# A change to a kernel

A Trainium2 kernel in Tile. Each change is traced through the code before it is run; then its result is given, and at the end why.

## The inputs

From the reference program:

~~~python
D_MODEL = 1024
BATCH = 1
SEQ = 2048
DEPTH = 1
CTX_LEN = 256
GRID_W = 64
EPS = 1e-6
NEG_INF = -1e30
GDN_HEADS = 4
GDN_DK = 128
GDN_DV = 128
GDN_QKV = GDN_HEADS * (2 * GDN_DK + GDN_DV)
GDN_WIDTH = GDN_HEADS * GDN_DV
SHORT_CONV = 5
CHUNK = 64
ATT_HEADS = 8
ATT_KV_HEADS = 2
ATT_GROUP = ATT_HEADS // ATT_KV_HEADS
ATT_HD = 64
ATT_WIDTH = ATT_HEADS * ATT_HD
ATT_KV_WIDTH = ATT_KV_HEADS * ATT_HD
WINDOW = 128
ATT_BLOCK = 128
ROPE_BASE = 10000.0
AXIS_DIM = ATT_HD // 2
STATE_SIZES = (GDN_QKV, 2 * GDN_HEADS, 2 * GDN_HEADS, ATT_KV_WIDTH, ATT_KV_WIDTH)
REST_SIZES = (GDN_WIDTH, ATT_WIDTH, ATT_WIDTH, D_MODEL, D_MODEL)
N_STATE = GDN_QKV + 4 * GDN_HEADS + 2 * ATT_KV_WIDTH
N_IN = N_STATE + GDN_WIDTH + 2 * ATT_WIDTH + 2 * D_MODEL
kernel_name = 'hybrid_gdn_swa_prefix_dit'
_drawn_inputs = setup_inputs
def setup_inputs(seed: int = 0) -> dict:
    key = jax.random.key(seed)
    ks = jax.random.split(key, 18)
    f32 = jnp.float32
    def nrm(k, shape, s):
        return jax.random.normal(k, shape, f32) * s
    x = nrm(ks[0], (BATCH, SEQ, D_MODEL), 1.0)
    c = nrm(ks[1], (BATCH, D_MODEL), 1.0)
    ctx = nrm(ks[2], (BATCH, CTX_LEN, D_MODEL), 1.0)
    c_ctx = nrm(ks[3], (D_MODEL,), 1.0)
    norm_w = 1.0 + nrm(ks[4], (DEPTH, D_MODEL), 0.02)
    w_mod = nrm(ks[5], (DEPTH, D_MODEL, 3 * D_MODEL), 0.5 * D_MODEL ** -0.5)
    b_mod = nrm(ks[6], (DEPTH, 3 * D_MODEL), 0.01)
    w_in = nrm(ks[7], (DEPTH, D_MODEL, N_IN), D_MODEL ** -0.5)
    conv_w = nrm(ks[8], (DEPTH, SHORT_CONV, GDN_QKV), SHORT_CONV ** -0.5)
    a_log = jnp.log(jax.random.uniform(ks[9], (DEPTH, 2, GDN_HEADS), f32, 1.0, 16.0))
    dt = jnp.exp(jax.random.uniform(ks[10], (DEPTH, 2, GDN_HEADS), f32, math.log(1e-3), math.log(1e-1)))
    dt_bias = dt + jnp.log(-jnp.expm1(-dt))
    gdn_norm_w = 1.0 + nrm(ks[11], (DEPTH, GDN_DV), 0.02)
    q_norm_w = 1.0 + nrm(ks[12], (DEPTH, ATT_HD), 0.02)
    k_norm_w = 1.0 + nrm(ks[13], (DEPTH, ATT_HD), 0.02)
    sink = nrm(ks[14], (DEPTH, ATT_HEADS), 0.5)
    w_proj_a = nrm(ks[15], (DEPTH, GDN_WIDTH, D_MODEL), GDN_WIDTH ** -0.5)
    w_proj_b = nrm(ks[16], (DEPTH, ATT_WIDTH, D_MODEL), ATT_WIDTH ** -0.5)
    w_out = nrm(ks[17], (DEPTH, D_MODEL, D_MODEL), D_MODEL ** -0.5)
    return {'x': x, 'c': c, 'ctx': ctx, 'c_ctx': c_ctx, 'norm_w': norm_w, 'w_mod': w_mod,
            'b_mod': b_mod, 'w_in': w_in, 'conv_w': conv_w, 'a_log': a_log, 'dt_bias': dt_bias,
            'gdn_norm_w': gdn_norm_w, 'q_norm_w': q_norm_w, 'k_norm_w': k_norm_w, 'sink': sink,
            'w_proj_a': w_proj_a, 'w_proj_b': w_proj_b, 'w_out': w_out}
def setup_inputs(seed=0):
    import zlib
    import numpy as np
    out = dict(_drawn_inputs(seed))
    spreads = {}
    factors = {'ctx': 7.737,
     'c_ctx': 3.769,
     'norm_w': 8.0,
     'b_mod': 8.0,
     'a_log': 3.843,
     'gdn_norm_w': 8.0,
     'q_norm_w': 8.0,
     'k_norm_w': 8.0,
     'sink': 8.0}
    for name, (base, spread) in spreads.items():
        noise = np.random.default_rng([zlib.crc32(name.encode()), seed]).standard_normal(out[name].shape)
        drawn = base * np.exp(spread * noise) if base else spread * noise
        out[name] = jnp.asarray(drawn.astype(out[name].dtype))
    for name, factor in factors.items():
        out[name] = (out[name] * factor).astype(out[name].dtype)
    return out
~~~

## The kernel

This version passes the check below. Parts that the changes do not touch are left out, as marked.

~~~python
from contextlib import ExitStack
import numpy as np
import concourse.bass as bass
import concourse.tile as tile
from concourse import mybir
F32 = mybir.dt.float32
F32R = mybir.dt.float32r
BF16 = mybir.dt.bfloat16
AF = mybir.ActivationFunctionType
ALU = mybir.AluOpType
AX = mybir.AxisListType
PSUM = bass.MemoryType.PSUM
DRAM = bass.MemoryType.DRAM
L, LC, D = 2048, 256, 1024
KT = D // 128
NB, NCB = L // 128, LC // 128
NC = NB + NCB
H = 4
EPS = 1e-6
C_ST, C_QB = 1536, 2320
C_ZA, C_ZB, C_GA, C_GB = 1808, 2832, 3344, 4368
NST = 272
def f32(ap):
    return ap.bitcast(F32)
def hybrid(tc, ins, out, dbg=None, upto=9):
    nc = tc.nc
    V, S, G, T = nc.vector, nc.scalar, nc.gpsimd, nc.tensor
    ctx = ExitStack()
    with ctx:
        _hybrid(ctx, tc, nc, V, S, G, T, ins, out, dbg, upto)
def _hybrid(ctx, tc, nc, V, S, G, T, ins, out, dbg, upto):
    dma = nc.sync.dma_start
    adma = nc.scalar.dma_start
    dram = ctx.enter_context(tc.tile_pool(name="dram", bufs=1, space=DRAM))
    cst = ctx.enter_context(tc.tile_pool(name="cst", bufs=1))
    pers = ctx.enter_context(tc.tile_pool(name="pers", bufs=1))
    def dscr(name, shape, dt=F32):
        return dram.tile(shape, dt, name=name)
    def mem(tag):
        if dbg is not None:
            print("MEM", tag, tile.free_sbuf_bytes_per_partition(tc))
    def dump(name, t):
        if dbg is not None and name in dbg:
            dma(dbg[name], t)
    ident = cst.tile([128, 128], F32, name="ident")
    dma(ident, ins["k_mats"][0])
    identr = cst.tile([128, 128], F32R, name="identr")
    V.tensor_copy(identr, ident)
    w_in = ins["w_in"][0]
    expo = cst.tile([128, 2], F32, name="expo")
    V.memset(expo[:, 0:1], -0.5)
    V.memset(expo[:, 1:2], 0.5)
    def rsq(o, x, j=0):
        G.tensor_tensor(o, x, expo[:, j:j + 1].to_broadcast(list(x.shape)), op=ALU.pow)
    cst2 = ctx.enter_context(tc.tile_pool(name="cst2", bufs=1))
    mats = cst2.tile([128, 5, 128], F32, name="mats")
    dma(mats, ins["k_mats"][1:6].rearrange("m p c -> p m c"))
    le, ge, gt, lt, ones = (mats[:, j] for j in range(5))
    modA = pers.tile([128, KT, 2], F32, name="modA")
    modB = pers.tile([128, KT, 2], F32, name="modB")
    silc = pers.tile([128, KT, 2], F32, name="silc")
    bg = pers.tile([128, NC, 16], F32, name="bg")
    rstd = pers.tile([128, NC], F32, name="rstd")
    beta = pers.tile([128, NC, 8], F32, name="beta")
    g = pers.tile([128, NC, 8], F32, name="g")
    ghi = pers.tile([128, NC, 8], F32R, name="ghi")
    glo = pers.tile([128, NC, 8], F32R, name="glo")
# ... lines 68 to 80 left out
    Xsp = [many(f"Xsp{d}_", NC, [H, 2, 64, 64]) for d in range(2)]
    gsp = dscr("gsp", [1, D])
    osp = many("osp", NB, [128, H * 128])
    zasp = many("zasp", 4, [4, 128, 512])
    zbsp = many("zbsp", 4, [4, 128, 512])
    gasp = many("gasp", 4, [8, 128, 512])
    gbsp = many("gbsp", 4, [8, 128, 512])
    ysp = many("ysp", 4, [128, KT, 512])
    yasp = many("yasp", 4, [4, 128, 512])
    ybsp = many("ybsp", 4, [4, 128, 512])
    hpools = []
    def hpool(name, groups):
        p = tc.tile_pool(name=name, bufs=1, side="right", reuse_waits="tile")
        hpools.append(p)
        p_ = p.__enter__()
        for gi in groups:
            n = LC if gi == 4 else 512
            hh[gi] = p_.tile([128, KT, n], F32R, name=f"hh{gi}", tag=f"hh{gi}")
            hl[gi] = p_.tile([128, KT, n], F32R, name=f"hl{gi}", tag=f"hl{gi}")
        return p_
    hh, hl = {}, {}
    hA = hpool("hA", [0, 1])
    hpool("hB", [2])
    pst = {"left": None, "right": None, "n": 0}
    def psum_phase(side, **banks):
        if pst[side]:
            pst[side][0].__exit__(None, None, None)
            pst[side] = None
        if banks:
            pst["n"] += 1
            pool = tc.tile_pool(name=f"ps{pst['n']}", bufs=1, space=PSUM, side=side, reuse_waits="tile")
            pst[side] = (pool, pool.__enter__(), banks)
            for tag, n in banks.items():
                pst[side][1].tile([128, 1024 if tag == "sc" else 512], F32, name=f"{tag}_", tag=tag, bufs=n)
    def psum(tag, shape, dt=F32, name=None):
        _, p, banks = pst["left" if tag in pst["left"][2] else "right"]
        return p.tile(shape, dt, name=name or tag, tag=tag, bufs=banks[tag])
    def acc(shape, dt=F32, name="acc"):
        return psum("acc", shape, dt, name)
    psum_phase("left", acc=4)
    psum_phase("right", hps=2, kt=1, dps=1)
    def hsrc(c):
        if c < NCB:
            return hh[4][:, :, c * 128:c * 128 + 128], hl[4][:, :, c * 128:c * 128 + 128]
        b = c - NCB
        o = (b % 4) * 128
        return hh[b // 4][:, :, o:o + 128], hl[b // 4][:, :, o:o + 128]
    def scalars1(pool):
        al = pool.tile([128, 8], F32, name="al")
        dtb = pool.tile([128, 8], F32, name="dtb")
        dma(al, ins["a_log"].rearrange("o d h -> o (d h)").to_broadcast([128, 8]))
        dma(dtb, ins["dt_bias"].rearrange("o d h -> o (d h)").to_broadcast([128, 8]))
        S.activation(al, al, AF.Exp)
        V.tensor_scalar(al, al, -1.0, None, op0=ALU.mult)
        sh = [128, NC, 8]
        S.activation(beta, bg[:, :, 0:8], AF.Exp, scale=-1.0)
        V.tensor_scalar(beta, beta, 1.0, None, op0=ALU.add)
        V.reciprocal(beta, beta)
        xx = pool.tile(sh, F32, name="spx")
        V.tensor_tensor(xx, bg[:, :, 8:16], dtb.unsqueeze(1).to_broadcast(sh), op=ALU.add)
        e = pool.tile(sh, F32, name="spe")
        S.activation(e, xx, AF.Abs)
        S.activation(e, e, AF.Exp, scale=-1.0)
        d = pool.tile(sh, F32, name="spd")
        V.tensor_scalar(d, e, 2.0, None, op0=ALU.add)
        V.reciprocal(d, d)
        V.tensor_tensor(e, e, d, op=ALU.mult)
        V.tensor_tensor(d, e, e, op=ALU.mult)
        p = pool.tile(sh, F32, name="spp")
        V.memset(p, 1.0 / 17)
        for n in range(15, 0, -2):
            V.tensor_tensor(p, p, d, op=ALU.mult)
            V.tensor_scalar(p, p, 1.0 / n, None, op0=ALU.add)
        V.tensor_tensor(p, p, e, op=ALU.mult)
        V.tensor_scalar(xx, xx, 0.0, None, op0=ALU.max)
        V.scalar_tensor_tensor(p, p, 2.0, xx, op0=ALU.mult, op1=ALU.add)
        V.tensor_tensor(g, p, al.unsqueeze(1).to_broadcast(sh), op=ALU.mult)
        V.tensor_copy(ghi, g)
        V.tensor_tensor(glo, g, f32(ghi), op=ALU.subtract)
    def decays(pool, matr, c):
        dps = psum("dps", [128, H, 128])
        n = 0
        for d, m in ((0, le), (1, ge)):
            for gx in (ghi, glo):
                gm = pool.tile([128, H, 128], F32R, name="gm", bufs=2)
                if n == 3:
                    for h in range(H):
                        S.activation(gm[:, h], m, AF.Copy, scale=f32(gx)[:, c, d * 4 + h:d * 4 + h + 1])
                else:
                    (G, V, V)[n].tensor_tensor(gm, f32(gx)[:, c, d * 4:d * 4 + 4].unsqueeze(2).to_broadcast([128, H, 128]),
                                               m.unsqueeze(1).to_broadcast([128, H, 128]), op=ALU.mult)
                T.matmul(dps, lhsT=matr[:, d], rhs=gm, start=n == 0, stop=n == 3)
                n += 1
        dt = pool.tile([128, H, 128], F32, name="dt", bufs=2)
        S.activation(dt, dps, AF.Exp)
        adma(Dsp[c], dt)
    def mod_gate(pool):
        gps = [psum(f"gd{n}", [1, 512], name=f"gps{n}") for n in range(2)]
        for n in range(2):
            ns = slice(n * 512, n * 512 + 512)
            cs_ = slice(2 * D + n * 512, 2 * D + n * 512 + 512)
            grow = pool.tile([1, 512], F32, name="grow", bufs=1)
            dma(grow, ins["b_mod"][:, cs_])
            for k in range(KT):
                wm = pool.tile([128, 512], F32, name="wmg")
                dma(wm, ins["w_mod"][0, k * 128:(k + 1) * 128, cs_])
                T.matmul(gps[n], lhsT=silc[:, k, 0:1], rhs=wm, start=k == 0, stop=k == KT - 1)
            V.tensor_tensor(grow, gps[n], grow, op=ALU.add)
            V.tensor_scalar(grow, grow, 0.5, None, op0=ALU.mult)
            dma(gsp[:, ns], grow)
    with tc.tile_pool(name="p1w", bufs=1, reuse_waits="tile") as pw, tc.tile_pool(name="p1a", bufs=2, reuse_waits="tile") as pa:
        px_ = tc.tile_pool(name="p0x", bufs=4, reuse_waits="tile")
        px = px_.__enter__()
        pm_ = tc.tile_pool(name="p0m", bufs=1, side="right", reuse_waits="tile")
        pm = pm_.__enter__()
        craw = pm.tile([128, KT, 2], F32, name="craw")
        dma(craw[:, :, 0], ins["c"][0].rearrange("(k p) -> p k", p=128))
        dma(craw[:, :, 1], ins["c_ctx"].rearrange("(k p) -> p k", p=128))
        nw = pm.tile([128, KT], F32, name="nw")
        dma(nw, ins["norm_w"][0].rearrange("(k p) -> p k", p=128))
        bm = pm.tile([128, 16], F32, name="bm")
        dma(bm, ins["b_mod"][0, 0:2 * D].rearrange("(k p) -> p k", p=128))
        ct = pm.tile([128, KT, 2], F32, name="ct")
        S.activation(ct, craw, AF.Tanh, scale=0.5)
        V.scalar_tensor_tensor(ct, ct, 1.0, craw, op0=ALU.add, op1=ALU.mult)
        V.tensor_scalar(silc, ct, 0.5, None, op0=ALU.mult)
        def load_x(c):
            xt = px.tile([128, D], F32, name="xt")
            src = ins["ctx"][0, c * 128:(c + 1) * 128] if c < NCB else ins["x"][0, (c - NCB) * 128:(c - NCB + 1) * 128]
            dma(xt, src)
            return xt
        def norm_x(c, xt):
            ss = px.tile([128, 2], F32, name="ss")
            for j in range(2):
                junk = px.tile([128, 512], BF16, name="junk", bufs=1)
                S.activation(junk, xt[:, j * 512:(j + 1) * 512], AF.Square, accum_out=ss[:, j:j + 1])
            G.tensor_tensor(ss[:, 0:1], ss[:, 0:1], ss[:, 1:2], op=ALU.add)
            ss = ss[:, 0:1]
            G.tensor_scalar(ss, ss, 1.0 / D, EPS, op0=ALU.mult, op1=ALU.add)
            rsq(rstd[:, c:c + 1], ss)
            V.tensor_scalar(xt, xt, rstd[:, c:c + 1], None, op0=ALU.mult)
        pre = []
        for c in range(NCB):
            xt = load_x(c)
            norm_x(c, xt)
            pre.append(xt)
        mps = [acc([2, 512], name=f"mps{n}") for n in range(4)]
        for k in range(KT):
            wm = pm.tile([128, 2 * D], F32, name="wm", bufs=2)
            dma(wm, ins["w_mod"][0, k * 128:(k + 1) * 128, 0:2 * D])
            for n in range(4):
                T.matmul(mps[n], lhsT=silc[:, k], rhs=wm[:, n * 512:(n + 1) * 512], start=k == 0, stop=k == KT - 1)
        mrow = pm.tile([2, 2 * D], F32, name="mrow")
        for n in range(4):
            V.tensor_copy(mrow[:, n * 512:(n + 1) * 512], mps[n])
        mtp = psum("kt", [128, 16, 2], name="mtp")
        for j in range(16):
            T.transpose(mtp[:, j], mrow[:, j * 128:(j + 1) * 128], ident[0:2, 0:2])
        modT = pm.tile([128, 16, 2], F32, name="modT")
        V.tensor_tensor(modT, mtp, bm.unsqueeze(2).to_broadcast([128, 16, 2]), op=ALU.add)
        V.tensor_copy(modB, modT[:, 0:8])
        V.scalar_tensor_tensor(modA, modT[:, 8:16], 1.0, nw.unsqueeze(2).to_broadcast([128, KT, 2]), op0=ALU.add, op1=ALU.mult)
        def make_h(xts, hi, lo, cc):
            n = len(xts) * 128
            for k in range(KT):
                ps = psum("hps", [128, 512])
                for j, xt in enumerate(xts):
                    T.transpose(ps[:, j * 128:(j + 1) * 128], xt[:, k * 128:(k + 1) * 128], ident)
                h32 = px.tile([128, 256], F32, name="h32", bufs=2)
                S.activation(h32[:, :n], ps[:, :n], AF.Identity, scale=modA[:, k, cc:cc + 1], bias=modB[:, k, cc:cc + 1])
                G.tensor_scalar(hi[:, k], h32[:, :n], 1.0, 1.0, op0=ALU.mult, op1=ALU.mult)
                V.tensor_tensor(lo[:, k], h32[:, :n], f32(hi[:, k]), op=ALU.subtract)
        pm_.__exit__(None, None, None)
        hpool("hB2", [3])
        hpool("hC", [4])
        make_h(pre, hh[4], hl[4], 1)
        def tm_weights(col, n):
            wh = pw.tile([128, KT, NST], F32R, name="wh", tag="wh")
            wl = pw.tile([128, KT, NST], F32R, name="wl", tag="wl")
            for k in range(KT):
                wr = pw.tile([128, NST], F32, name="wr", tag="wr", bufs=3)
                dma(wr[:, :n], w_in[k * 128:(k + 1) * 128, col:col + n])
                S.copy(wh[:, k, :n], wr[:, :n])
                V.tensor_tensor(wl[:, k, :n], wr[:, :n], f32(wh[:, k, :n]), op=ALU.subtract)
            return wh[:, :, :n], wl[:, :, :n]
        def tm_dense(c, wh, wl, n):
            ps = acc([128, 512], name="tmps")
            xh, xl = hsrc(c)
            for k in range(KT):
                T.matmul(ps[:, :n], lhsT=xh[:, k], rhs=wh[:, k], start=k == 0, stop=False)
                T.matmul(ps[:, :n], lhsT=xl[:, k], rhs=wh[:, k], start=False, stop=False)
                T.matmul(ps[:, :n], lhsT=xh[:, k], rhs=wl[:, k], start=False, stop=k == KT - 1)
            return ps[:, :n]
        wn = pa.tile([128, 4, 64], F32, name="wn", bufs=1)
# ... lines 275 to 281 left out
        def qk_norm_rope(pool, bufs, ps, nh, c, j):
            ps = ps.rearrange("p (h d) -> p h d", d=64)
            sq = pool.tile([128, 4, 64], F32, name="sq", tag="sq", bufs=bufs)
            S.activation(sq[:, :nh], ps, AF.Square)
            ss = pool.tile([128, 4], F32, name="ssn", bufs=bufs)
            V.tensor_reduce(ss[:, :nh], sq[:, :nh], axis=AX.X, op=ALU.add)
            G.tensor_scalar(ss[:, :nh], ss[:, :nh], 1.0 / 64, EPS, op0=ALU.mult, op1=ALU.add)
            rsq(ss[:, :nh], ss[:, :nh])
            xn = pool.tile([128, 4, 64], F32, name="xn", bufs=bufs)[:, :nh]
            V.tensor_tensor(xn, ps, ss[:, :nh].unsqueeze(2).to_broadcast([128, nh, 64]), op=ALU.mult)
            y = xn
            if c < NCB:
                V.tensor_tensor(y, xn, wn[:, j].unsqueeze(1).to_broadcast([128, nh, 64]), op=ALU.mult)
                return y
            cw = pool.tile([128, 2, 64], F32, name="cw", bufs=bufs)
            dma(cw, ins["k_rope"][(c - NCB) * 128:(c - NCB + 1) * 128])
            G.tensor_tensor(cw, cw, wn[:, j:j + 2], op=ALU.mult)
            t2 = pool.tile([128, 4, 64], F32, name="t2", tag="sq", bufs=bufs)[:, :nh]
# ... lines 300 to 307 left out
        def state_block(c, ps):
            S.copy(bg[:, c], ps[:, 0:16])
            vst = pa.tile([128, 2, 2, 64], F32R, name="vst")
# ... lines 311 to 315 left out
            kh = pa.tile([128, 2, 2, 2, 64], F32R, name="kh", tag="kh")
            S.copy(kh[:, :, 0], y.unsqueeze(2).to_broadcast([128, 2, 2, 64]))
            V.tensor_tensor(kh[:, :, 1, 0], y, f32(kh[:, :, 0, 0]), op=ALU.subtract)
            V.tensor_copy(kh[:, :, 1, 1], f32(kh[:, :, 1, 0]))
            kt = psum("kt", [128, 2, 2, 128], F32R)
            for h in range(2):
                for x in range(2):
                    T.transpose(kt[:, h, x], kh[:, h, x].rearrange("p r d -> p (r d)"), identr)
            ks = pa.tile([128, 2, 2, 128], F32, name="ks", tag="ks")
            S.copy(ks, f32(kt))
            for h in range(2):
                dma(Ksp[h, :, :, c * 128:(c + 1) * 128].rearrange("x p t -> p x t"), ks[:, h])
        def q_block(pool, bufs, c, hv, ps):
            y = qk_norm_rope(pool, bufs, ps, 4, c, 2)
            qh = pool.tile([128, 4, 2, 64], F32R, name="qh", tag="kh", bufs=bufs)
            S.copy(qh[:, :, 0], y)
            V.tensor_tensor(qh[:, :, 1], y, f32(qh[:, :, 0]), op=ALU.subtract)
            kt = psum("kt", [128, 4, 128], F32R)
            for h in range(4):
                T.transpose(kt[:, h], qh[:, h].rearrange("p x d -> p (x d)"), identr)
            qs = pool.tile([128, 4, 128], F32, name="qs", tag="ks", bufs=bufs)
            S.copy(qs, f32(kt))
            adma(Qsp[c - NCB, :, hv * 4:hv * 4 + 4], qs)
        mem("p1a")
        wh, wl = tm_weights(C_ST, NST)
# ... lines 341 to 354 left out
        with tc.tile_pool(name="p1d", bufs=1, reuse_waits="tile") as pd:
            matr = pd.tile([128, 2, 128], F32R, name="matr")
# ... lines 357 to 365 left out
    pers2 = ctx.enter_context(tc.tile_pool(name="pers2", bufs=1))
    br = pers2.tile([128, NC, 8], F32, name="br")
    brs = pers2.tile([128, NC, 8], F32, name="brs")
    npre = pers2.tile([128, NC, 8], F32, name="npre")
    suf = pers2.tile([128, NC, 8], F32, name="suf")
    tot = pers2.tile([128, NC, 8], F32, name="tot")
    ssk = pers2.tile([128, NC, H], F32, name="ssk")
    rk2 = pers2.tile([128, NC, H], F32, name="rk2")
    rin = pers2.tile([128, NC, H], F32, name="rin")
    alpha = pers2.tile([128, NB, H], F32, name="alpha")
    cw = pers2.tile([128, 12, 5], F32, name="cw")
    wq_ = tc.tile_pool(name="wts", bufs=2, reuse_waits="tile")
    wq = wq_.__enter__()
    def weights(src, kt):
        wh = wq.tile([128, KT, 128], F32R, name="wh")
        wl = wq.tile([128, KT, 128], F32R, name="wl")
        for k in range(0, kt, 4):
            wr = wq.tile([128, 4, 128], F32, name="wr", bufs=2)
            dma(wr, src[k * 128:(k + 4) * 128].rearrange("(k p) c -> p k c", p=128))
            G.tensor_scalar(wh[:, k:k + 4], wr, 1.0, 1.0, op0=ALU.mult, op1=ALU.mult)
            V.tensor_tensor(wl[:, k:k + 4], wr, f32(wh[:, k:k + 4]), op=ALU.subtract)
        return wh, wl
    def fm_dense(ps, w, xh, xl, kt=KT):
        wh, wl = w
        for k in range(kt):
            T.matmul(ps, lhsT=wh[:, k], rhs=xh[:, k], start=k == 0, stop=False)
            T.matmul(ps, lhsT=wh[:, k], rhs=xl[:, k], start=False, stop=False)
            T.matmul(ps, lhsT=wl[:, k], rhs=xh[:, k], start=False, stop=k == kt - 1)
    def scalars2(pool):
        for d in range(2):
            V.tensor_tensor(br[:, :, d * 4:d * 4 + 4], beta[:, :, d * 4:d * 4 + 4], rk2, op=ALU.mult)
        for d in range(2):
            gd = g[:, :, d * 4:d * 4 + 4]
            for m, dst in (((le, ge)[d], npre), ((gt, lt)[d], suf), (ones, tot)):
                ps = psum("gps", [128, NC, 4])
                T.matmul(ps, lhsT=m, rhs=gd, start=True, stop=True)
                S.activation(dst[:, :, d * 4:d * 4 + 4], ps, AF.Exp)
        V.tensor_scalar(npre, npre, -1.0, None, op0=ALU.mult)
        V.tensor_tensor(brs, br, suf, op=ALU.mult)
        for j in range(2):
            ps = psum("zt", [72, 128])
            T.transpose(ps, br[:, j * 9:j * 9 + 9].rearrange("p c d -> p (c d)"), ident)
            bt = pool.tile([72, 128], F32, name="bt", tag="st")
            S.activation(bt, ps, AF.Copy, scale=-1.0)
            dma(brT[j * 9:j * 9 + 9].rearrange("c d t -> (c d) t"), bt)
    psum_phase("right", zt=2, gps=2)
    ev_ = tc.tile_pool(name="ev", bufs=2, reuse_waits="tile")
    ev = ev_.__enter__()
    pb_ = tc.tile_pool(name="p1b", bufs=2, reuse_waits="tile")
    pb = pb_.__enter__()
    for t in range(5):
        dma(cw[:, :, t], ins["conv_w"][0, t].rearrange("(m p) -> p m", p=128))
    last_conv = [None]
    def conv(y, m, n):
        a = pb.tile([128, 512], F32, name="cacc")[:, :n]
        S.activation(a, y[:, 0:n], AF.Copy, scale=cw[:, m, 0:1])
        for t in range(1, 5):
            V.scalar_tensor_tensor(a, y[:, t:t + n], cw[:, m, t:t + 1], a, op0=ALU.mult, op1=ALU.add)
        S.activation(y[:, 0:n], a, AF.Tanh, scale=0.5)
        last_conv[0] = V.scalar_tensor_tensor(a, y[:, 0:n], 1.0, a, op0=ALU.add, op1=ALU.mult)
        return a
    def decay_of(h, c0, nn):
        dt = pb.tile([128, 4, 128], F32, name="dtl", bufs=1)[:, :nn]
        dma(dt, Dsp[c0:c0 + nn, :, h].rearrange("c p i -> p c i"))
        return dt
    def finish(m, z, c0, n):
        h = m % 4
        nn = n // 128
        b0 = c0 - NCB
        zc = [z[:, j * 128:(j + 1) * 128] for j in range(nn)]
        spill = lambda dst, t: dma(dst.rearrange("c p d -> p c d"), t)
        if m < 4:
            dma(qTsp[h, :, b0 * 128:b0 * 128 + n], z)
            kT = pb.tile([128, 4, 128], F32, name="kTl", tag="st")
            dma(kT, kTsp[h, :, c0 * 128:c0 * 128 + n].rearrange("p (c t) -> p c t", t=128))
        elif m < 8:
            dma(kTsp[h, :, c0 * 128:c0 * 128 + n], z)
        ps = psum("zt", [128, 4, 128])
        for j in range(nn):
            T.transpose(ps[:, j], zc[j], ident)
        if m < 8:
            dt = decay_of(h, c0, nn)
            for j in range(nn):
                junk = pb.tile([128, 128], BF16, name="junk", bufs=1)
                dst = ssk[:, c0 + j, h:h + 1] if m >= 4 else alpha[:, b0 + j, h:h + 1]
                S.activation(junk, ps[:, j], AF.Square, accum_out=dst)
            gps = psum("gps", [128, 4, 128])
            for j in range(nn):
                T.matmul(gps[:, j], lhsT=zc[j] if m >= 4 else kT[:, j], rhs=zc[j], start=True, stop=True)
            p = pb.tile([128, 4, 128], F32, name="p", tag="o")[:, :nn]
            V.tensor_tensor(p, gps[:, :nn], dt, op=ALU.mult)
            spill((Psp[c0:c0 + nn] if m >= 4 else QDsp[b0:b0 + nn])[:, :, h], p)
        if m >= 4:
            st = pb.tile([128, 4, 128], F32, name="st")[:, :nn]
# ... lines 460 to 465 left out
        if 4 <= m < 8:
            pps = psum("gps", [128, 4, 128])
            for j in range(nn):
                T.transpose(pps[:, j], p[:, j], ident)
            pt = pb.tile([128, 4, 128], F32, name="pt", tag="o")[:, :nn]
            S.copy(pt, pps[:, :nn])
            spill(PTsp[c0:c0 + nn, :, h], pt)
    def qkv(order, after):
        w = weights(w_in[:, order[0] * 128:order[0] * 128 + 128], KT)
        for mi, m in enumerate(order):
# ... lines 476 to 478 left out
            for si, (xh, xl, c0, n) in enumerate(segs):
                ps = acc([128, 512], name="lps")[:, :n]
                fm_dense(ps, w, xh, xl)
                y = pb.tile([128, 516], F32, name="y", bufs=4)
# ... lines 483 to 518 left out
    bs_ = tc.tile_pool(name="base", bufs=1, side="right", reuse_waits="tile")
    bs = bs_.__enter__()
    qkv([0, 1, 2, 3], None)
    def base(npool, pool, fr, bk):
        n = 8 * len(fr)
        h1 = max(32, n)
        N = npool.tile([128, 64, 64], F32, name="N")
        nb = npool.tile([128, 64], F32, name="nb")
# ... lines 527 to 536 left out
        V.tensor_tensor(N[0:h1], N[0:h1], nb[0:h1].unsqueeze(1).to_broadcast([h1, 64, 64]), op=ALU.mult)
        V.tensor_tensor(N[h1:h1 + n], N[h1:h1 + n], nb[h1:h1 + n].unsqueeze(2).to_broadcast([n, 64, 64]), op=ALU.mult)
        yield 9
        A = N[0:h1 + n]
        for m in range(1, 63):
            tmp = pool.tile([128, 992], F32, name="btmp")
            r = 63 - m
            tv = tmp[0:h1 + n, :r * m].rearrange("p (r j) -> p r j", j=m)
            V.tensor_tensor(tv, A[:, m + 1:, m].unsqueeze(2).to_broadcast([h1 + n, r, m]),
                            A[:, m, 0:m].unsqueeze(1).to_broadcast([h1 + n, r, m]), op=ALU.mult)
            V.tensor_tensor(A[:, m + 1:, 0:m], A[:, m + 1:, 0:m], tv, op=ALU.add)
            yield 2 * (65 + 1.04 * r * m) / 1e3
        G.affine_select(A, A, pattern=[[1, 64], [-1, 64]], base=0, channel_multiplier=0,
                        compare_op=ALU.is_gt, fill=0.0)
        V.memset(A.rearrange("p r c -> p (r c)")[:, ::65], 1.0)
        for d, chunks in ((0, fr), (1, bk)):
            for ci, c in enumerate(chunks):
                p0 = d * h1 + ci * 8
                dma(Xsp[d][c].rearrange("h b r c -> (h b) r c"), N[p0:p0 + 8])
        yield 1
    def rest(ev, m, groups):
        col, dst, mm = ((C_ZA, zasp, m) if m < 4 else (C_ZB, zbsp, m - 4) if m < 8 else
                        (C_GA, gasp, m - 8) if m < 16 else (C_GB, gbsp, m - 16))
        w = weights(w_in[:, col + mm * 128:col + mm * 128 + 128], KT)
        return w, dst, mm
    def rest_run(ev, job, m, gi):
        w, dst, mm = job
        ps = acc([128, 512], name="rps")
        fm_dense(ps, w, hh[gi], hl[gi])
        t = ev.tile([128, 512], F32, name="rt", bufs=2)
        S.activation(t, ps, AF.Tanh, scale=0.5)
        if m < 8:
            V.scalar_tensor_tensor(t, t, 1.0, ps, op0=ALU.add, op1=ALU.mult)
        (dma if m < 8 else adma)(dst[gi][mm], t)
    BESIDE = 18
    NWO = 5
    LAT = lambda *cs: [NCB + c for c in cs]
    mem("p1b q")
    pb_.__exit__(None, None, None)
    psum_phase("left")
    psum_phase("left", acc=3)
    psum_phase("right", mg0=1, mg1=1, og=1, gd0=1, gd1=1)
    def gates(ms, gis):
        job = rest(ev, ms[0], None)
        for i, m in enumerate(ms):
            for j, gi in enumerate(gis):
                rest_run(ev, job, m, gi)
                if j == 0:
                    nxt = rest(ev, ms[i + 1], None) if i + 1 < len(ms) else None
            job = nxt
    gates(list(range(24)), (2, 3))
    p_base = [tc.cur_priority]
    bs2_ = tc.tile_pool(name="base2", bufs=1, reuse_waits="tile")
    bs2 = bs2_.__enter__()
    for fr, bk, np_ in (([0, 1] + LAT(*range(0, 6)), [0, 1] + LAT(*range(10, 16)), bs2),
                        (LAT(*range(6, 14)), LAT(*range(2, 10)), bs),
                        (LAT(14, 15), LAT(0, 1), bs2)):
        with tc.issue_after(last_conv[0].ins):
            for _ in base(np_, bs2, fr, bk):
                pass
        p_base.append(tc.cur_priority)
    mem("r1a")
    with tc.tile_pool(name="gp", bufs=2, reuse_waits="tile") as gp:
        mod_gate(gp)
    bs_.__exit__(None, None, None)
    hpools.pop().__exit__(None, None, None)
    hpools.pop().__exit__(None, None, None)
    def att_consts(pool):
        kc = pool.tile([128, 2, 2, LC], F32R, name="kc")
        for h in range(2):
            dma(f32(kc[:, h]), Ksp[h, :, :, 0:LC].rearrange("x p t -> p x t"))
        vc = pool.tile([128, NCB, 2, 128], F32R, name="vc")
        dma(f32(vc), Vsp[0:NCB].rearrange("c p h x -> p c h x"))
        bmats = pool.tile([128, 3, 128], BF16, name="bmats")
        V.tensor_copy(bmats[:, 0], ident)
        mraw = pool.tile([128, 2, 128], F32, name="mraw", tag="qr", bufs=1)
        dma(mraw, ins["k_mats"][6:8].rearrange("m p c -> p m c"))
        V.tensor_copy(bmats[:, 1:3], mraw)
        sk = pool.tile([128, 2, 8], F32, name="sk")
        dma(sk[:, 0], ins["sink"].to_broadcast([128, 8]))
        V.tensor_scalar(sk[:, 1], sk[:, 0], -1.0, None, op0=ALU.mult)
        return kc, vc, sk, bmats
    def attention(pool, big, blocks, cc):
        kc, vc, sk, bmats = cc
        identb, mprev, mnext = (bmats[:, j] for j in range(3))
        def queries(n):
            lo_b, hi_b = max(n - 1, 0), min(n + 1, NB - 1)
            nw_ = hi_b - lo_b + 1
            W = nw_ * 128
            t0 = (NCB + lo_b) * 128
            qT = pool.tile([128, 8, 128], F32R, name="qT")
            dma(f32(qT), Qsp[n])
            kw = big.tile([128, 2, 2, 384], F32R, name="kw")
            for h in range(2):
                dma(f32(kw[:, h, :, :W]), Ksp[h, :, :, t0:t0 + W].rearrange("x p t -> p x t"))
            vw = pool.tile([128, 3, 2, 128], F32R, name="vw", bufs=2)
            dma(f32(vw[:, :nw_]), Vsp[NCB + lo_b:NCB + hi_b + 1].rearrange("c p h x -> p c h x"))
            return kw, vw, qT, nw_
        def scores(n, kv, qq):
            kw, vw, qT, nw_ = qq
            W = nw_ * 128
            p = big.tile([128, 4, 640], F32, name="pr", bufs=3)
            sm = pool.tile([128, 4, 4], F32, name="sm", bufs=3)
            for h in range(4):
                ps = psum("sc", [128, 1024])
                o = 512 - W
                hd = kv * 4 + h
# ... lines 644 to 654 left out
                V.tensor_scalar(sm[:, h, 1:2], sm[:, h, 0:1], -0.125, sk[:, 1, hd:hd + 1], op0=ALU.mult, op1=ALU.min)
                S.activation(p[:, h, :W + 256], s_, AF.Exp, scale=0.125, bias=sm[:, h, 1:2], accum_out=sm[:, h, 2:3])
            es = pool.tile([128, 4], F32, name="es")
            V.tensor_tensor(es, sm[:, :, 1], sk[:, 0, kv * 4:kv * 4 + 4], op=ALU.add)
# ... lines 659 to 665 left out
        def weighted(n, kv, qq, p):
            kw, vw, qT, nw_ = qq
            szb = pool.tile([64, 4, 128], F32, name="szb", bufs=1)
            gate = lambda t: t[n // 4][kv * 2:kv * 2 + 2, :, n % 4 * 128:n % 4 * 128 + 128].rearrange(
                "m (e d) t -> d (m e) t", e=2)
            dma(szb, gate(zbsp))
            av = psum("av", [128, 4, 128])
            nk = nw_ + NCB
            for kb in range(nk):
                pt = psum("pt", [128, 4, 128])
                for h in range(4):
                    T.transpose(pt[:, h], p[:, h, kb * 128:kb * 128 + 128], ident)
                ph = big.tile([128, 4, 128], F32R, name="ph")
                S.copy(ph, pt)
                pl = pool.tile([128, 4, 128], F32R, name="pl")
# ... lines 681 to 684 left out
            t = pool.tile([64, 4, 128], F32, name="avt", bufs=1)
# ... lines 686 to 691 left out
        def start(i):
            n, kv = units[i]
            if n not in qs:
                qs[n] = queries(n)
            pr[i] = scores(n, kv, qs[n])
        AHEAD = 2
# ... lines 698 to 703 left out
    def merge(pool, d, c):
        X = pool.tile([128, H, 128], F32, name=f"mx{d}", bufs=2)
# ... lines 706 to 708 left out
        off = pool.tile([128, H, 64], F32, name=f"moff{d}", bufs=2)
        dma(off[64:128], (PTsp, Psp)[d][c][64:128, :, 0:64])
        tps = psum(f"mg{d}", [128, H, 128], name="mtp")
        for h in range(H):
            T.transpose(tps[:, h], X[:, h], ident)
        brb = br[:, c, d * 4:d * 4 + 4].unsqueeze(2).to_broadcast([128, H, 64])
        y1 = off if d == 0 else pool.tile([128, H, 64], F32, name=f"my{d}")
        yps = psum(f"mg{d}", [128, H, 128], name="myp")
        eps_ = psum(f"mg{d}", [128, H, 128], name="mep")
        if d == 0:
            W = pool.tile([128, H, 128], F32, name="mw", bufs=2)
# ... lines 720 to 735 left out
    def scan_consts(pool):
        gw = pool.tile([128, 1], F32, name="gw")
        dma(gw, ins["gdn_norm_w"][0].rearrange("(p o) -> p o", o=1))
        V.tensor_scalar(gw, gw, 0.5, None, op0=ALU.mult)
        al2 = pool.tile([128, NB, H], F32, name="al2")
        V.tensor_tensor(al2, alpha, alpha, op=ALU.mult)
        V.tensor_scalar(al2, al2, 1.0 / 128, None, op0=ALU.mult)
        return gw, al2
    def finalize(pool, b, o, cs, d):
        gw, al2 = cs
        ss = pool.tile([128, H], F32, name="fss", bufs=2)
        for h in range(H):
            junk = pool.tile([128, 128], BF16, name="fjunk")
            S.activation(junk, o[:, h], AF.Square, accum_out=ss[:, h:h + 1])
        G.tensor_tensor(ss, ss, al2[:, b], op=ALU.mult)
        G.tensor_scalar(ss, ss, EPS, 1.0, op0=ALU.add, op1=ALU.mult)
        rsq(ss, ss)
        G.tensor_tensor(ss, ss, alpha[:, b], op=ALU.mult)
        V.tensor_tensor(o, o, ss.unsqueeze(2).to_broadcast([128, H, 128]), op=ALU.mult)
        sza = pool.tile([128, H, 128], F32, name="sza", bufs=2)
        dma(sza, zasp[b // 4][:, :, b % 4 * 128:b % 4 * 128 + 128].rearrange("h p t -> p h t"))
        def rest():
            ps = psum(f"mg{1 - d}", [128, H, 128], name="fps")
            for h in range(H):
                T.transpose(ps[:, h], o[:, h], ident)
            V.scalar_tensor_tensor(sza, ps, gw, sza, op0=ALU.mult, op1=ALU.mult)
            dma(yasp[b // 4][:, :, b % 4 * 128:b % 4 * 128 + 128].rearrange("h p t -> p h t"), sza)
        return rest
    def scan(pool, pool2, cs):
# ... lines 765 to 768 left out
        def bc(t, d, c):
            return t[:, c, d * 4:d * 4 + 4].unsqueeze(2).to_broadcast([128, H, 128])
        def chain(d, st, W):
            c = orders[d][st]
            last = st == NC - 1
            k4 = pool.tile([128, H, 128], F32, name=f"k4{d}", bufs=2)
            if not last:
                dma(k4, ksp[c])
            x = pool.tile([128, H, 128], F32, name=f"x{d}", bufs=2)
            dma(x, vsp[c])
            S0 = state[d]
            if S0 is not None:
                kT4 = pool.tile([128, H, 128], F32, name=f"kT{d}")
                dma(kT4, kTsp[:, :, c * 128:(c + 1) * 128].rearrange("h p t -> p h t"))
                ps = psum(f"gd{d}", [128, H, 128], name="ksps")
                for h in range(H):
                    T.matmul(ps[:, h], lhsT=kT4[:, h], rhs=S0[:, h], start=True, stop=True)
                for h in range(H):
                    V.scalar_tensor_tensor(x[:, h], ps[:, h], npre[:, c, d * 4 + h:d * 4 + h + 1], x[:, h],
                                           op0=ALU.mult, op1=ALU.add)
            vps = psum(f"gd{d}", [128, H, 128], name="vps")
            for h in range(H):
                T.matmul(vps[:, h], lhsT=W[:, h], rhs=x[:, h], start=True, stop=True)
            if not last:
                v3 = pool.tile([128, H, 128], F32, name=f"v3{d}")
                V.tensor_tensor(v3, vps, bc(brs, d, c), op=ALU.mult)
            v2 = None
            if c >= NCB:
                v2 = pool.tile([128, H, 128], F32, name=f"v2{d}", bufs=2)
                for h in range(H):
                    S.activation(v2[:, h], vps[:, h], AF.Copy, scale=br[:, c, d * 4 + h:d * 4 + h + 1])
            if not last:
                sps = psum(f"gd{d}", [128, H, 128], name="sps")
                for h in range(H):
                    T.matmul(sps[:, h], lhsT=k4[:, h], rhs=v3[:, h], start=True, stop=True)
                S1 = pool.tile([128, H, 128], F32, name=f"S{d}", bufs=2)
# ... lines 805 to 812 left out
        def output(d, st, S0, v2):
            c = orders[d][st]
            b = c - NCB
            qT4 = pool2.tile([128, H, 128], F32, name=f"qT{d}", bufs=2)
            dma(qT4, qTsp[:, :, b * 128:(b + 1) * 128].rearrange("h p t -> p h t"))
            qd = pool2.tile([128, H, 128], F32, name=f"qd{d}", bufs=2)
            dma(qd, QDsp[b])
            sgn = 1 if d == 0 else -1
            G.affine_select(qd, qd, pattern=[[0, H], [sgn, 128]], base=0, channel_multiplier=-sgn,
                            compare_op=ALU.is_ge, fill=0.0)
            aps = psum("og", [128, H, 128], name="aps")
            for h in range(H):
                T.matmul(aps[:, h], lhsT=qT4[:, h], rhs=S0[:, h], start=True, stop=True)
            oa = pool2.tile([128, H, 128], F32, name=f"oa{d}", bufs=2)
# ... lines 827 to 831 left out
            else:
                V.tensor_tensor(oa, aps, bc(npre, d, c), op=ALU.mult)
            ops_ = psum("og", [128, H, 128], name="ops")
            for h in range(H):
                T.matmul(ops_[:, h], lhsT=qd[:, h], rhs=v2[:, h], start=True, stop=True)
# ... lines 837 to 842 left out
        W = [merge(pool, d, orders[d][0]) for d in range(2)]
        for st in range(NC):
# ... lines 845 to 847 left out
            if st + 1 < NC:
                W = [merge(pool, d, orders[d][st + 1]) for d in range(2)]
# ... lines 850 to 856 left out
    with tc.tile_pool(name="scan", bufs=1, side="right", reuse_waits="tile") as scp:
        scl_ = tc.tile_pool(name="scan2", bufs=1, reuse_waits="tile")
# ... lines 859 to 867 left out
    def proj_w():
        wp = []
        for a, nm in enumerate(("w_proj_a", "w_proj_b")):
            wh = hA.tile([128, 4, D], F32R, name="wph", tag=f"hh{a}")
            wl = hA.tile([128, 4, D], F32R, name="wpl", tag=f"hl{a}")
            for k in range(4):
                for j in range(2):
                    cs_ = slice(j * 512, j * 512 + 512)
                    wr = wq.tile([128, 512], F32, name="wpr", tag="wr", bufs=2)
# ... lines 877 to 881 left out
    def load_y(pool, gi):
        yy = []
        for src, po, tags in ((yasp, wq, ("wh", "wl")), (ybsp, pool, ("ybh", "ybl"))):
            hs, ls = [], []
            for k in range(4):
                if k % 2 == 0:
                    yh = po.tile([128, 2, 512], F32R, name="yh", tag=tags[0])
                    yl = po.tile([128, 2, 512], F32R, name="yl", tag=tags[1])
                yr = wq.tile([128, 512], F32, name="yr", tag="wr", bufs=2)
# ... lines 891 to 897 left out
    def project(pool, wp, gi):
        yy = load_y(pool, gi)
        for m in range(KT):
            us = []
            ms = slice(m * 128, m * 128 + 128)
            for j, tsp in enumerate((gasp, gbsp)):
                ps = acc([128, 512], name="pps")
                (wh, wl), (hs, ls) = wp[j], yy[j]
                for k in range(4):
# ... lines 907 to 909 left out
                if j == 0:
                    t = ev.tile([128, 512], F32, name="ta", tag="rt", bufs=2)
                else:
                    t = pool.tile([128, 512], F32, name="tb")
# ... lines 914 to 917 left out
            dma(ysp[gi][:, m], us[0])
    psum_phase("left")
    psum_phase("right")
    psum_phase("left", acc=1)
    psum_phase("right", sc=2, pt=2, av=1)
    al_ = tc.tile_pool(name="attl", bufs=2, reuse_waits="tile")
    al = al_.__enter__()
    ar_ = tc.tile_pool(name="attr", bufs=2, side="right", reuse_waits="tile")
# ... lines 926 to 929 left out
    with tc.tile_pool(name="proj", bufs=2, reuse_waits="tile") as pj:
        for gi in (1, 2, 0):
            project(pj, wp, gi)
        mem("r2")
        psum_phase("right")
        psum_phase("left")
        psum_phase("left", acc=8)
        p_last = tc.cur_priority
        project(pj, wp, 3)
    ar_.__exit__(None, None, None)
    al_.__exit__(None, None, None)
    with tc.tile_pool(name="p4r", bufs=2, side="right", reuse_waits="tile") as pr4, \
            tc.tile_pool(name="p4", bufs=2, reuse_waits="tile") as p4:
        yh0 = p4.tile([128, KT, 256], F32R, name="yh0", bufs=1)
        yl0 = p4.tile([128, KT, 256], F32R, name="yl0", bufs=1)
        woh, wol = [], []
        with tc.high_priority(tc.cur_priority - p_last):
            for k in range(KT):
                if k < NWO:
                    woh.append((p4 if k < 2 else pr4).tile([128, D], F32R, name=f"woh{k}", bufs=1))
                    wol.append(pr4.tile([128, D], F32R, name=f"wol{k}", bufs=1))
                else:
                    if (k - NWO) % 2 == 0:
                        wo4 = hA.tile([128, 4, D], F32R, name="wo4", tag=("hh0", "hl0")[(k - NWO) // 2])
                    woh.append(wo4[:, (k - NWO) % 2 * 2])
                    wol.append(wo4[:, (k - NWO) % 2 * 2 + 1])
                for n in range(2):
                    ns = slice(n * 512, n * 512 + 512)
                    wr = pr4.tile([128, 512], F32, name="wor", bufs=4)
# ... lines 959 to 961 left out
        gbc = p4.tile([128, D], F32, name="gbc", bufs=1)
        dma(gbc, gsp.to_broadcast([128, D]))
        for i, hb in enumerate([2 * gi + j for gi in (1, 2, 0, 3) for j in range(2)]):
            yh = p4.tile([128, KT, 256], F32R, name=f"yh{i % 2}", bufs=1) if i else yh0
            yl = p4.tile([128, KT, 256], F32R, name=f"yl{i % 2}", bufs=1) if i else yl0
            for k in range(0, KT, 2):
                yr = p4.tile([128, 2, 256], F32, name="yq")
                adma(yr, ysp[hb // 2][:, k:k + 2, hb % 2 * 256:hb % 2 * 256 + 256])
                S.copy(yh[:, k:k + 2], yr)
                V.tensor_tensor(yl[:, k:k + 2], yr, f32(yh[:, k:k + 2]), op=ALU.subtract)
            tiles = [(tb, n, acc([128, 512], name="ops")) for tb in range(2) for n in range(2)]
            def products(tb, n, ps, ks):
                sl = slice(tb * 128, tb * 128 + 128)
                ns = slice(n * 512, n * 512 + 512)
                for k in ks:
                    T.matmul(ps, lhsT=yh[:, k, sl], rhs=woh[k][:, ns], start=k == 0, stop=False)
                    T.matmul(ps, lhsT=yh[:, k, sl], rhs=wol[k][:, ns], start=False, stop=False)
                    T.matmul(ps, lhsT=yl[:, k, sl], rhs=woh[k][:, ns], start=False, stop=k == KT - 1)
# ... lines 980 to 982 left out
            for tb, n, ps in tiles:
# ... lines 984 to 986 left out
                if n == 0:
                    xr = p4.tile([128, D], F32, name="xr")
                    dma(xr, ins["x"][0, b * 128:(b + 1) * 128])
                t = p4.tile([128, 512], F32, name="og")
# ... lines 991 to 997 left out
    wq_.__exit__(None, None, None)
    psum_phase("left")
def constants():
    i = np.arange(128)
# ... lines 1002 to 1006 left out
    cols = np.tile(np.arange(64, dtype=np.float32), L // 64)
# ... lines 1008 to 1014 left out
_INS = ["x", "c", "ctx", "c_ctx", "norm_w", "w_mod", "b_mod", "w_in", "conv_w", "a_log", "dt_bias",
        "gdn_norm_w", "q_norm_w", "k_norm_w", "sink", "w_proj_a", "w_proj_b", "w_out"]
def kernel(**inputs):
# ... lines 1018 to 1023 left out
    for n, a in host.items():
        arrays[f"in_{n}_dram"] = a
        aps[n] = nc.dram_tensor(f"in_{n}_dram", a.shape, mybir.dt.from_np(a.dtype), kind="ExternalInput").ap()
    o = nc.dram_tensor("out_0_dram", (1, L, D), F32, kind="ExternalOutput").ap()
# ... lines 1028 to 1032 left out
~~~

## The check

Each version is built for the chip and then run in the instruction-level simulator with its race detector on. The run must end, and the outputs must be finite and agree with the reference within bounds. A version can fail by a data race, a semaphore race, a deadlock, NaN or inf, wrong values, a read of memory that it has not written, or a refusal by the build. The simulator fills memory that was never written with NaN and refuses most reads of bytes that still belong to an earlier tile. Tile gives a tile its slot at its first write; tiles of one tag take their slots in the order in which the code first writes them, while other ready work may be reordered; a deadlock over slots is found when the kernel is built. The race detector takes semaphore waits and drains, with what follows from them, as order. Queue order serves between TensorE's matmuls and transposes, except in the row-tile case below; on another engine it does not order a compute instruction's write after an earlier compute instruction's read, whatever the distance. It also counts as data races, when nothing orders them, two engines on one PSUM bank and 32-partition quadrant, reads included; two matmuls from different row tiles of one tiling mode into one bank and quadrant; and two Pool instructions in which different Q7 cores both read or both write the same 16 partitions, the cores being counted from each operand's start partition. A wait on an engine's compute instruction covers its earlier compute instructions. Most reads of SBUF or PSUM bytes last written under another tensor's name are refused, padding included.

## Change 1, to the kernel above

~~~diff
--- before.py
+++ after.py
@@ -117,8 +117,8 @@
         return p.tile(shape, dt, name=name or tag, tag=tag, bufs=banks[tag])
     def acc(shape, dt=F32, name="acc"):
         return psum("acc", shape, dt, name)
-    psum_phase("left", acc=4)
-    psum_phase("right", hps=2, kt=1, dps=1)
+    psum_phase("left", acc=3)
+    psum_phase("right", hps=3, kt=1, dps=1)
     def hsrc(c):
         if c < NCB:
             return hh[4][:, :, c * 128:c * 128 + 128], hl[4][:, :, c * 128:c * 128 + 128]
@@ -408,7 +408,7 @@
             bt = pool.tile([72, 128], F32, name="bt", tag="st")
             S.activation(bt, ps, AF.Copy, scale=-1.0)
             dma(brT[j * 9:j * 9 + 9].rearrange("c d t -> (c d) t"), bt)
-    psum_phase("right", zt=2, gps=2)
+    psum_phase("right", zt=3, gps=2)
     ev_ = tc.tile_pool(name="ev", bufs=2, reuse_waits="tile")
     ev = ev_.__enter__()
     pb_ = tc.tile_pool(name="p1b", bufs=2, reuse_waits="tile")
@@ -573,8 +573,6 @@
     LAT = lambda *cs: [NCB + c for c in cs]
     mem("p1b q")
     pb_.__exit__(None, None, None)
-    psum_phase("left")
-    psum_phase("left", acc=3)
     psum_phase("right", mg0=1, mg1=1, og=1, gd0=1, gd1=1)
     def gates(ms, gis):
         job = rest(ev, ms[0], None)
~~~

### Trace

1. Hunks in order.
 - Hunk 1: the first left PSUM phase goes from `acc=4` to `acc=3`, and the first right phase goes from `hps=2` to `hps=3`. `kt=1` and `dps=1` are unchanged.
 - Hunk 2: the second right phase goes from `zt=2` to `zt=3`, with `gps=2` unchanged.
 - Hunk 3: the exit of the left phase and its reopening as `acc=3` before `gates` are removed, so the first left pool stays open until the attention phase.

2. Bank totals. Each of these tags takes a [128, 512] F32 tile, which is 2048 bytes per partition, or one bank. The Trainium skill gives 8 banks of 2 KiB per partition.
 - First phase: 3 + (3 + 1 + 1) = 8.
 - Second phase: 3 + (3 + 2) = 8.
 - Gates and scan phase: 3 + (1+1+1+1+1) = 8.
 No phase overflows PSUM, so no space refusal comes from these lines.

3. Who uses `acc` in the first phase? `tm_dense` takes one tile per call, accumulates 24 matmuls and returns it. The modulation code takes four at once: `mps = [acc([2, 512], name=f"mps{n}") for n in range(4)]`. `acc` calls `psum("acc", ...)`, which passes `tag=tag, bufs=banks[tag]`. That is now 3, so four tiles share three slots. The question is whether all four must be live together.

4. First trip, k=0. `T.matmul(mps[n], lhsT=silc[:, k], ..., start=k == 0, ...)` runs for n=0, 1, 2, 3. mps0, mps1 and mps2 take slots 0, 1 and 2 at their first writes. The placeholder `acc_` tile of `psum_phase` is never written and holds no slot. mps3's first write needs a fourth slot, so one of mps0 to mps2 must be released first.

5. When is mps0 released? Its last accessor is `V.tensor_copy(mrow[:, n * 512:(n + 1) * 512], mps[n])` with n=0. That copy reads the sum after the matmul with k=7 (`stop=k == KT - 1`). mps1 and mps2 have copies of the same kind, so none of the three is free before its own k=7 matmul has run.

6. Can reordering rescue it by running the k=1..7 matmuls of mps0 before mps3's k=0? They need their `wm` tiles: `wm = pm.tile([128, 2 * D], F32, name="wm", bufs=2)`, with one DMA per k.
 - k=0 and k=1 take the two `wm` slots, so matmuls n=0..2 of k=0 and k=1 could run.
 - The DMA of k=2 writes a third `wm`, which needs the k=0 tile released.
 - The k=0 `wm` is also read by the mps3 matmul at n=3, which has no slot, so it is not released.
 - The middle trip k=2 therefore never loads, and neither does k=7.

7. The cycle is closed: mps3 at k=0 waits for a release of mps0, mps1 or mps2. That release waits for a k=7 matmul, which waits for `wm` of k=7. The `wm` ring waits for the k=0 `wm` to be released, and that waits for mps3 at k=0. Nothing printed breaks it: the copies to `mrow` come after the loop, and there is no other pool for mps3.

8. Does an earlier `acc` tile alter this? None is written before `mps`, since `norm_x` and `load_x` use no PSUM. The failure needs no particular schedule.

9. Remaining places.
 - `hps=3` serves only the transposes of `make_h`, and one more slot loosens the ring there.
 - `zt=3` serves `scalars2` and `finish`, one tile at a time.
 - Hunk 3 removes the left pool's turnover. The later `rest_run` tiles then follow the `lps` tiles in the same three-slot ring, each ordered by its release. `psum_phase("right", mg0=1, ...)` still closes its own right pool.
 - The `qkv` body is partly left out, but the printed lines show one `lps` per segment, finished before the next. No verdict rests on it.

10. Weighing. The slot cycle of steps 4 to 7 is certain and is met while the kernel is being scheduled, before any simulated instruction. The bank totals and the other hunks raise no earlier fault. The forecast is a deadlock over the `acc` slots, reported by the build at the modulation matmuls.

Verdict before the run: it deadlocks (chance of passing: 3 in 100).

### Result

The version deadlocked.

~~~text
DeadlockException: Deadlock detected!
Tile wm_260 (needed by I-261, InstDMACopy from kernel.py::230) is waiting for a slot of tag 'wm' (without tag= or offset=, a tile's tag is its name) of pool 'p0m' (bufs=2); all of that tag's slots are held by wm_248, wm_254.
Tile xt_730 (needed by I-731, InstDMACopy from kernel.py::210) is waiting for a slot of tag 'xt' (without tag= or offset=, a tile's tag is its name) of pool 'p0x' (bufs=4); all of that tag's slots are held by xt_222, xt_233, xt_534, xt_545.
Tile cw_846 (needed by I-847, InstDMACopy from kernel.py::297) is waiting for a slot of tag 'cw' (without tag= or offset=, a tile's tag is its name) of pool 'p1a' (bufs=2); all of that tag's slots are held by cw_650, cw_709.
Tile hps_354 (needed by I-355, InstMatmult from kernel.py::248) is waiting for a slot of tag 'hps' (without tag= or offset=, a tile's tag is its name) of pool 'ps2' (bufs=3); all of that tag's slots are held by hps_333, hps_340, hps_347.
Tile mps3_247 (needed by I-253, InstMatmult from kernel.py::232) is waiting for a slot of tag 'acc' of pool 'ps1' (bufs=3); all of that tag's slots are held by mps0_244, mps1_245, mps2_246.
Tile wh_2151 (needed by I-2155, InstTensorCopy from kernel.py::263) is waiting for a slot of tag 'wh' (without tag= or offset=, a tile's tag is its name) of pool 'p1w' (bufs=1); all of that tag's slots are held by wh_396.
Tile wr_2165 (needed by I-2166, InstDMACopy from kernel.py::262) is waiting for a slot of tag 'wr' (without tag= or offset=, a tile's tag is its name) of pool 'p1w' (bufs=3); all of that tag's slots are held by wr_2153, wr_2157, wr_2161.
If the tiles on a line above must be live at the same time, raise bufs= for their tag or give some of them another tag.
  line 1026, in kernel: with tile.TileContext(nc, schedule_with_timeline_sim=True) as tc:
~~~

## Trying a fix

Steps 4 to 7 found this: `mps3_247` (I-253) waits for tag `acc` of `ps1`, held by `mps0_244`, `mps1_245`, `mps2_246`, and `wm_260` for `wm_248`, `wm_254`. The fourth sum needs a bank outside `acc`; `dps` has one, idle until `decays`.

~~~diff
--- before.py
+++ after.py
@@ -225,5 +225,5 @@
             norm_x(c, xt)
             pre.append(xt)
-        mps = [acc([2, 512], name=f"mps{n}") for n in range(4)]
+        mps = [acc([2, 512], name=f"mps{n}") for n in range(3)] + [psum("dps", [2, 512], name="mps3")]
         for k in range(KT):
             wm = pm.tile([128, 2 * D], F32, name="wm", bufs=2)
~~~

Three sums fill `acc=3` and the fourth takes the single `dps` slot, so all four can stay live and `wm` keeps turning. The copy into `mrow` frees that slot for `decays`. The space totals remain 8 banks in every phase. The remaining risk is a left-out user that needs four `acc` tiles at once or an earlier `dps` tile, but the printed dense users each take one, so a pass is likely. Chance of passing: 90 in 100.

The patched version passed the check.

The run confirms that four live sums fit three `acc` slots plus the `dps` slot, and that later left-phase users manage with three; the patched version was not run on a chip. The patch cures the fault and keeps all three hunks. By the printed bodies it gives up no overlap with `decays`: its matmuls read `gm`, made from `ghi` and `glo`, which come from `bg`, and the copy of `mps3` into `mrow` feeds `modA`, which `make_h` applies to the rows that `tm_dense` projects. The lines that pass those products to `state_block` and call `decays` are left out. No hunk was tested alone, and no other printed place needs mending.

## Why change 1 failed

A tag's slot is freed only when the last access of its tile is done, so tiles gathered over one loop and read after it need a slot each, unless the loop can run to its end for some of them before the others are first written. The rule comes from the message and the code. The two-slot `wm` ring keeps the loop from running ahead for three sums only. Before the change, `acc=4` gave each of the four its own slot.

On a chip. The build stops while the instructions are being ordered, so no program exists and nothing reaches a chip.

The trace in hindsight. The forecast was right. Steps 4 to 7 decided it and hold, and the message confirms them. The counts hold as well: 8 banks in each of the three phases, and 24 matmuls per `tm_dense` call. Step 9 rests on left-out lines where it says of `lps` "finished before the next": the printed lines show the allocation and `fm_dense`, not the release. The patched version keeps `acc=3` and passes, which settles that three slots suffice for the later left-phase users in the simulator.

To carry over. When `bufs` of a PSUM tag is lowered, count for every user of the tag, one-off setup code included, the tiles accumulated across the same loop and read only after it. If they outnumber the slots, check whether the inputs' ring blocks the loop from running ahead.
